# A change to a kernel

A Trainium2 kernel in raw Bass. Each change is traced through the code before it is run; then its result is given, and at the end why.

## The inputs

From the reference program:

~~~python
D_MODEL = 1024
BATCH = 1
SEQ = 512
DEPTH = 2
N_MEM = 256
XA_HEADS = 4
XA_HD = D_MODEL // XA_HEADS
W_A = D_MODEL
H_A = 8
HD_A = W_A // H_A
CONV_A = 4
C_RG = 8.0
W_B = D_MODEL // 2
POOL_WINDOWS = (2, 4, 8, 16)
G_B = len(POOL_WINDOWS)
HD_B = W_B // G_B
IN_AB = 2 * W_A + W_B
OUT_AB = W_A + W_B
CONV_C = 31
D_FF = 3 * D_MODEL
CONV_F = 3
EPS = 1e-6
N_EVEN = (DEPTH + 1) // 2
N_ODD = DEPTH // 2
DEPTH_2 = 1
GRID_W = 64
HEAD_DIM = 64
RWKV_HEADS = 8
RWKV_WIDTH = RWKV_HEADS * HEAD_DIM
DECAY_RANK = 64
ICLR_RANK = 64
GATE_RANK = 128
NA_HEADS = 8
NA_WIDTH = NA_HEADS * HEAD_DIM
NA_MAX_WIN_ROWS = 8
NA_WIN_COLS = 16
N_GROUPS = 4
EXPERTS_PER_GROUP = 8
N_EXPERTS = N_GROUPS * EXPERTS_PER_GROUP
D_EXPERT = 256
TOP_K_IN_GROUP = 2
RMS_EPS = 1e-6
GN_EPS = 64e-5
NEG_INF = -1e30
RWKV_COLS = 3 * RWKV_WIDTH + 2 * DECAY_RANK + 2 * ICLR_RANK + GATE_RANK
NA_COLS = 3 * NA_WIDTH
GATE_COLS = 2 * D_MODEL
IN_COLS = RWKV_COLS + NA_COLS + GATE_COLS
def setup_inputs(seed=0):
    out = dict(first_inputs(seed))
    for name, value in second_inputs(seed + 1).items():
        if name != "x":
            out[name + "_2"] = value
    return out
def setup_inputs(seed=0):
    import zlib
    import numpy as np
    out = dict(_drawn_inputs(seed))
    spreads = {}
    factors = {'a_gate_x_b': 4.694,
     'a_gate_a_b': 8.0,
     'c_b_pw1': 3.386,
     'c_ln_b': 3.149,
     'xa_norm': 4.07,
     'xa_mem_norm': 2.908,
     'lnx_g_2': 2.937,
     'lnx_b_2': 6.447,
     'q_gain_2': 8.0,
     'k_gain_2': 8.0,
     'rpb_2': 7.654,
     'b_gate_2': 8.0,
     'b_router_group_2': 46.943,
     'b_router_expert_2': 3.135}
    for name, (base, spread) in spreads.items():
        noise = np.random.default_rng([zlib.crc32(name.encode()), seed]).standard_normal(out[name].shape)
        drawn = base * np.exp(spread * noise) if base else spread * noise
        out[name] = __import__('jax').numpy.asarray(drawn.astype(out[name].dtype))
    for name, factor in factors.items():
        out[name] = (out[name] * factor).astype(out[name].dtype)
    return out
~~~

## The kernel

This version passes the check below. Parts that the changes do not touch are left out, as marked.

~~~python
from contextlib import ExitStack
import numpy as np
import concourse.bass as bass
from concourse import mybir
F32 = mybir.dt.float32
F32R = mybir.dt.float32r
U8 = mybir.dt.uint8
U32 = mybir.dt.uint32
ALU = mybir.AluOpType
ACT = mybir.ActivationFunctionType
AX_X = mybir.AxisListType.X
P = 128
D = 1024
S = 512
KT = D // P
# ... lines 16 to 25 left out
GRID_W = 64
HEAD = 64
RW = 512
WIN_COLS = 16
N_GROUPS, PER_GROUP = 4, 8
N_EXPERTS = N_GROUPS * PER_GROUP
D_EXPERT = 256
CHUNK = 64
SPARE = 2 * S // P - 1
BLOCKS = N_EXPERTS + SPARE
WIDE, ROWS_AHEAD = 4, 3
# ... lines 37 to 57 left out
    at, n = {}, 0
    for key, _, _ in _vector_names():
        at[key] = n
# ... lines 61 to 63 left out
        at[key] = n
        n += taps * width // P
    for key in ("q_gain", "k_gain"):
        at[key] = n
# ... lines 68 to 90 left out
def _consts():
# ... lines 92 to 103 left out
    c["ones"] = np.ones((P, P))
    c["seg8"] = np.broadcast_to((np.arange(32) % 8 != 0), (P, 32))
    c["seg4"] = np.broadcast_to((np.arange(16) % 4 != 0), (P, 16))
    return {k: np.ascontiguousarray(v, np.float32) for k, v in c.items()}
def _rwkv_consts():
    p = np.arange(P)
    t, s = p[:, None] % CHUNK, np.arange(CHUNK)[None, :]
    c = {"ident2": t == s}
    c["strict0"], c["incl0"] = t > s, t >= s
    c["strict1"], c["incl1"] = t < s, t <= s
    c["reset"] = np.broadcast_to(np.arange(S) % CHUNK != 0, (P, S))
# ... lines 115 to 126 stand in the diff
    masks = []
    for l in range(LEVELS):
        half = 1 << l
        block = (t // (2 * half) == s // (2 * half)) & (t // half > s // half)
        masks += [block, (t // (2 * half) == s // (2 * half)) & (t // half < s // half)]
    return np.ascontiguousarray(np.stack(masks, axis=1).astype(np.float32))
def _places(arrays):
    at, n = {}, 0
    for k, v in arrays.items():
        at[k] = (n, v.shape[1])
        n += v.shape[1]
    return at, n
class Line:
    counting = True
    def __init__(self, sem, step=1):
        self.sem, self.step, self.count, self.value = sem, step, 0, {}
    def mark(self, *event):
        self.count += self.step
        assert self.value.get(event, self.count) == self.count, event
        self.value[event] = self.count
        return self.sem, self.step
    def at(self, *event):
        return self.sem, (self.value.get(event, self.step) if Line.counting else self.value[event])
    def now(self):
        return self.sem, self.count
class Counting:
    def matmul(self, *args, **kw):
        return self
    transpose = activation = tensor_tensor = scalar_tensor_tensor = tensor_scalar = tensor_copy = matmul
    tensor_reduce = tensor_tensor_scan = copy_predicated = reciprocal = memset = matmul
    dma_start = indirect_dma_start = matmul
    def then_inc(self, *args):
        return self
# ... lines 160 to 166 stand in the diff
        lines.append(Line(stack.enter_context(nc.semaphore(name)), step))
        return lines[-1]
    def dma_line(name):
        return line(name, 16)
    def sb(ctx, name, shape, dt=F32):
        return ctx.enter_context(nc.sbuf_tensor(name, shape, dt))
    RAW, SLOTS = 2, 3
    x = sb(stack, "x", [P, KT, S])
    square = sb(stack, "square", [P, 2, S])
# ... lines 176 to 183 left out
    def const(name):
        a, n = c_at[name]
        return cst[:, a:a + n]
    def vcol(name, i=0):
        return vec[:, col[name] + i:col[name] + i + 1]
# ... lines 189 to 191 left out
    place = {what: n for n, what in enumerate(plan)}
# ... lines 193 to 223 left out
                m["square"] = sb(inner, f"xa{l}_square", [P, 2, N_MEM])
# ... lines 225 to 247 left out
    STAGES = 6
# ... lines 249 to 269 left out
            one = {m: sb(ph, f"rw_{m}{d}", [P, S]) for m in ("A", "B", "K", "Bh", "Kh")}
# ... lines 271 to 286 left out
    second_half = ExitStack()
    ring2 = open_ring(second_half, "_2")
    with ExitStack() as ph:
# ... lines 290 to 293 left out
    with ExitStack() as ph:
        e_rcol = sb(ph, "e_rstd_col", [P, 4])
        e_rb = sb(ph, "e_router_b", [P, 36])
        ec_at, n_ec = _places(_expert_consts())
# ... lines 298 to 309 stand in the diff
        return ring1 if n < mixers_at else ring2
    def unit(n, cols):
        return [ring(n)[part][n % SLOTS][:, :].rearrange("p (k c) -> p k c", c=cols) for part in ("hi", "lo")]
# ... lines 313 to 346 left out
    pe_e, act_e, dve_e = line("pe_experts"), line("act_experts"), line("dve_experts")
    e_const_load = dma_line("e_loads")
    RAWS = RAW + WIDE
# ... lines 350 to 356 stand in the diff
    gather_dma = [dma_line(f"e_gather{t}") for t in range(4)]
    out_store = [dma_line(f"out_store{i}") for i in range(2)]
    bank_turn, bank_of, bank_freed = [0], {}, [None] * 7
    def take_bank(T, name, freed_by, *event):
        b = bank_turn[0] % 7
        assert bank_of.get(name, b) == b, name
        bank_turn[0] += 1
        if bank_freed[b]:
            T.wait_ge(*bank_freed[b][0].at(*bank_freed[b][1]))
        bank_freed[b] = (freed_by, event)
        bank_of[name] = b
        return bank[b]
    def held(*name):
        return bank[bank_of[name]]
# ... lines 371 to 399 left out
    def matmul(T, out_ap, lhsT, rhs, first=True, last=True):
        return T.matmul(out_ap, lhsT, rhs, start=first, stop=last, skip_group_check=True)
# ... lines 402 to 405 left out
    def project(T, n, cols, c, acts, tiles, b, done, event, ready=None, width=S, rest=None):
# ... lines 407 to 417 left out
    def stt(V, out_ap, in0, scalar, in1, op0, op1):
        return V.scalar_tensor_tensor(out=out_ap, in0=in0, scalar=scalar, in1=in1, op0=op0, op1=op1)
    def ts(V, out_ap, a, s1, s2, op0, op1=None):
        return V.tensor_scalar(out_ap, a, s1, None, op0) if s2 is None else V.tensor_scalar(out_ap, a, s1, s2, op0, op1)
    NORMS = ["ab_norm", "xa_norm0", "f_norm0", "c_norm", "xa_norm1", "f_norm1", None, "norm1_g", "norm2_g"]
# ... lines 423 to 429 left out
    def act_norm_tile(A, i, j, x_ready, xg_free=None, square_free=None):
        A.wait_ge(*x_ready)
        if i == 6:
# ... lines 433 to 435 left out
            A.activation(xg_of(7)[0][:, j, :], x[:, j, :], ACT.Identity, scale=both_gains[:, j:j + 1]).then_inc(
# ... lines 437 to 441 left out
            A.activation(gained[j % 2], x[:, j, :], ACT.Square, scale=vcol("final", j)).then_inc(
                *act_norm.mark(7, "square", j))
        elif NORMS[i] is not None:
            if xg_free:
                A.wait_ge(*xg_free)
            A.activation(xg_of(i)[0][:, j, :], x[:, j, :], ACT.Identity,
                         scale=vcol(NORMS[i], j)).then_inc(*act_norm.mark(i, "hi", j))
# ... lines 449 to 452 left out
        A.activation(square[:, j % 2, :], x[:, j, :], ACT.Square).then_inc(*act_norm.mark(i, "square", j))
# ... lines 454 to 463 left out
    def pool_norm_sums(G, i, beside=None):
        if i:
            G.wait_ge(*pe_norm.at(i - 1, "sum"))
        for j in range(KT):
            if beside and j % 2 == 0:
                beside(G, j // 2)
            if i == 6 and j == 1:
                G.wait_ge(*act_norm.at(7, "square", 1))
                G.tensor_tensor(gained_sum, gained[0], gained[1], ALU.add).then_inc(*pool_norm.mark(7, "sum", 1))
            elif i == 6 and 1 < j < KT - 1:
                G.wait_ge(*act_norm.at(7, "square", j))
                G.wait_ge(*pool_norm.at(7, "sum", j - 1))
                G.tensor_tensor(gained_sum, gained_sum, gained[j % 2], ALU.add).then_inc(*pool_norm.mark(7, "sum", j))
            if j == 1:
                G.wait_ge(*act_norm.at(i, "square", 1))
                G.tensor_tensor(square_sum_of(i), square[:, 0, :], square[:, 1, :], ALU.add).then_inc(
                    *pool_norm.mark(i, "sum", 1))
            elif 1 < j < KT - 1:
                G.wait_ge(*act_norm.at(i, "square", j))
# ... lines 483 to 500 left out
    def normed(i):
        return dve_norm.at(i, "rstd")
    def pe_out(T, units, cols, acts, tiles, done, tag, i=None, ready=None, opened=None, after=None):
# ... lines 504 to 515 left out
    def act_out(A, units, cols, added, tag, i, xg_free, square_free, beside=None, after=None, taken=0):
# ... lines 517 to 528 left out
    def dve_out(V, units, cols, done, added, tag, i=None, bias=None, beside=None, after=None, taken=0):
# ... lines 530 to 672 left out
        A.activation(decay_e, decay_s, ACT.Exp, scale=-1.0).then_inc(*act_ab.mark("decay_exp"))
    def act_mixer(A):
        def head(h):
# ... lines 676 to 679 left out
            A.activation(ab_xr[:, h % 2, :], ab_zr[:, h % 2, :], ACT.Identity, scale=ab_tap(h)(CONV_A - 1),
                         bias=vcol("a_conv_b", h)).then_inc(*act_ab.mark("xr", h))
# ... lines 682 to 772 left out
    def dve_mixer(V):
# ... lines 774 to 797 left out
        def pool(g):
            u = src = pool_u[g]
            for st in range(g + 1):
                dst = pool_scratch[g][(g - st) % 2]
# ... lines 802 to 917 left out
    def act_xa_mem(A, l, u):
        m = xa[l]
        for k in (2 * u, 2 * u + 1):
            A.wait_ge(*memory_free(l))
            A.wait_ge(*mem_load[k % 2].at(l, k))
            A.activation(m["m_hi"][:, k, :], xa_mem[:, k % 2, :], ACT.Identity,
                         scale=vcol(f"xa_mem_norm{l}", k)).then_inc(*act_xa.mark(l, "m_hi", k))
# ... lines 925 to 965 left out
    def act_xa_begin(A, l):
        act_take(A, place[(f"wk{l}", 0)])
        A.wait_ge(*pe_xa.at(l, "mem_sum"))
        A.activation(xa_m_rstd[:, :], held(l, "mem_sum")[:, 0:N_MEM], ACT.Sqrt, scale=1.0 / D,
                     bias=const("eps")).then_inc(*act_xa.mark(l, "m_root"))
# ... lines 971 to 980 left out
    def pe_xa_stage(T, l):
# ... lines 982 to 987 left out
        def values(u):
# ... lines 989 to 991 left out
            for t in range(2):
                b = take_bank(T, (l, "v", u, t), dve_xa, l, "v", u, t)
                rows = slice(t * P, (t + 1) * P)
# ... lines 995 to 1055 left out
    def act_xa_stage(A, l):
# ... lines 1057 to 1059 left out
        for h in range(XA_HEADS):
            act_take(A, place[(f"wv{l}", h)])
            for pair in range(2):
# ... lines 1063 to 1067 left out
                for u in range(2):
                    A.activation(m["p"][:, pair, u, :], sc[:, u, :], ACT.Exp, scale=XA_HD ** -0.5,
                                 bias=st[:, 2 + u:3 + u], accum_out=st[:, 4 + u:5 + u]).then_inc(
# ... lines 1071 to 1158 left out
    def act_ffn(A, l):
        m, i = ffn[l], f_norm_before(l)
        for p in range(3):
            for j in range(KT):
# ... lines 1163 to 1165 left out
                A.activation(m["g"][:, s, :], m["z"][:, s, :], ACT.Identity, scale=f_tap(l, ch)(CONV_F - 1),
                             bias=vcol(f"f_dw_b{l}", ch)).then_inc(*act_f.mark(l, "g", ch))
# ... lines 1168 to 1430 left out
    def act_second(A):
# ... lines 1432 to 1456 left out
        for m in range(2 * KT):
# ... lines 1458 to 1461 left out
            A.activation(p_stage[:, i % STAGES, :], p_stage[:, i % STAGES, :], ACT.Sigmoid,
                         bias=vcol("b_gate", m)).then_inc(*act_p.mark("out", i))
    def dve_second(V):
# ... lines 1465 to 1471 left out
        for s, (name, u, c, mu) in enumerate(p_shifts):
            dst, z = shift_target(s), p_shift[:, s % 2, :]
# ... lines 1474 to 1496 left out
        for t in range(4):
            dve_take(V, place[("na_qk", t)])
            for c in range(2):
                i = P_QK + 2 * t + c
                dst = p_stage[:, i % STAGES, :]
# ... lines 1502 to 1518 left out
    def side_by_side(quarter, tail, attention):
# ... lines 1520 to 1523 left out
        heads, others, running, begun, step = [attention()], [], [], 0, 0
# ... lines 1525 to 1549 left out
    def blocks(b, n):
# ... lines 1551 to 1612 left out
    def pe_mixers(T):
# ... lines 1614 to 1627 left out
        def direction(t, d):
# ... lines 1629 to 1633 left out
            rows, cols = slice(d * HEAD, (d + 1) * HEAD), slice(t * P, (t + 1) * P)
# ... lines 1635 to 1645 left out
            def products(name, lhs, rhs, freed_by, freed):
                for q in range(2):
                    b = take_bank(T, (name, t, d, q), freed_by, freed, t, q)
                    for i in range(4):
                        for e in range(2):
                            rows, c = half_rows(q ^ e), half_rows(2 * i + e)
# ... lines 1652 to 1715 left out
            for par in range(2):
                hc = slice(par * HEAD, (par + 1) * HEAD)
                for c in range(8):
                    i, rows, b = c // 2, slice((c % 2) * HEAD, (c % 2 + 1) * HEAD), b_eo[c % 2]
# ... lines 1720 to 1815 left out
    def act_mixers(A):
# ... lines 1817 to 1896 left out
        def tail(t):
# ... lines 1898 to 1906 left out
            A.activation(rw_tail[:, 1, :], held("tail_var", t)[:, :], ACT.Sqrt, scale=1.0 / HEAD,
                         bias=const("gn_eps")).then_inc(*act_tail.mark("root", t))
# ... lines 1909 to 1936 left out
    def dve_mixers(V):
# ... lines 1938 to 1979 left out
            V.tensor_tensor(t3, t2, t0, ALU.subtract).then_inc(*done.mark("before", t))
# ... lines 1981 to 2057 left out
                V.tensor_tensor(St[:, c_next, :], held("S", t, d, step)[:, 0:HEAD], N_[:, c, :], ALU.add).then_inc(
                    *done.mark("S", t, step))
# ... lines 2060 to 2072 left out
            V.tensor_tensor(yt, yt, tz, ALU.mult).then_inc(*dve_tail.mark("normed", t))
# ... lines 2074 to 2086 left out
        def attention():
            for h in range(8):
                yield
                for qt in range(4):
                    st = na_stat[:, qt, :]
                    rows = na_bias[:, 6 - 2 * qt:14 - 2 * qt, :].rearrange("p m k -> p (m k)")
# ... lines 2093 to 2114 left out
    def pool_mixers(G):
# ... lines 2116 to 2119 left out
        def direction(t, d):
# ... lines 2121 to 2144 left out
            G.tensor_tensor(one["MT2"][:, t % 2], rconst("ident2").unsqueeze(1).to_broadcast([P, 8, HEAD]),
                            one["DC"][:, :].unsqueeze(2).to_broadcast([P, 8, HEAD]), ALU.mult).then_inc(
# ... lines 2147 to 2158 left out
        def attention():
            for h in range(8):
                for a in range(2):
                    G.wait_ge(*na_bias_load[a].at(h))
                G.tensor_tensor(na_bias[:, :, :], na_bias[:, :, :],
                                const("na_mask").unsqueeze(1).to_broadcast([P, 14, GRID_W]), ALU.add).then_inc(
# ... lines 2165 to 2174 left out
    def sp_combine(Y):
# ... lines 2176 to 2178 left out
        def load_gate(m):
            Y.dma_start(mix_gate[:, m % 4, :], p_spill[20 + m]).then_inc(*gate_reload[m % 4].mark(m))
        Y.wait_ge(*ya_store.at(3))
        Y.dma_start(mix_y[:, 0, :, :], y_spill[0]).then_inc(*y_reload[0].mark("y"))
# ... lines 2183 to 2185 left out
        Y.dma_start(mix_y[:, 1, :, :], y_spill[1]).then_inc(*y_reload[1].mark("y"))
# ... lines 2187 to 2195 left out
        Y.dma_start(x[:, :, :], x_spill).then_inc(*x_reload.mark("x"))
# ... lines 2197 to 2263 left out
    router_unit = place[("router", 0)]
    e_places = [0]
    def piece(*shape):
        n = int(np.prod(shape))
        ap = e_small[:, e_places[0]:e_places[0] + n]
        e_places[0] += n
        return ap.rearrange("p (a b) -> p a b", a=shape[0]) if len(shape) > 1 else ap
    r_logits, r_g_top = piece(4, 36), piece(4, 1)
    r_g_one, r_g_tmp, r_p_group = piece(4, 4), piece(4, 4), piece(4, 1)
# ... lines 2273 to 2288 stand in the diff
        return (3 * k - 1, 3 * k) if k else (0, 1)
    def down_at(k):
        return 3 * k + 4 if k + 1 < BLOCKS else 3 * k + 2
# ... lines 2292 to 2304 left out
    def sp_load_expert(Y, m):
        e, u = e_units[m]
        row = (3 * e + u) * P
        Y.dma_start(e_raws[m % RAWS], expert_rows[row:row + P, :]).then_inc(*e_raw_load[m % RAWS].mark(m))
# ... lines 2309 to 2313 left out
    def sp_experts(Y):
        Y.wait_ge(*normed(8))
        Y.dma_start(e_c[:, :], econsts).then_inc(*e_const_load.mark("constants"))
        Y.dma_start(e_rb[:, :], router_b).then_inc(*e_const_load.mark("bias"))
# ... lines 2318 to 2330 stand in the diff
                for m in gate_at(k):
                    sp_use(Y, m)
            if k >= 1:
                sp_use(Y, down_at(k - 1))
                Y.wait_ge(*act_e.at("y", k - 1))
# ... lines 2336 to 2341 left out
        Y.wait_ge(*out_store[0].at(2))
        Y.wait_ge(*out_store[1].at(3))
    def pe_rows_of_tile(T, j):
# ... lines 2345 to 2351 stand in the diff
        for half in range(2):
            b = take_bank(T, ("turn", k, half), dve_e, "h_lo", k, half)
            for c in range(4):
                kt = 4 * half + c
                mm = T.transpose(b[:, c * P:(c + 1) * P], e_h_row[:, k % ROWS_AHEAD, kt * P:(kt + 1) * P],
                                 const("ident"))
            mm.then_inc(*pe_e.mark("turn", k, half))
    def pe_gate_up(T, k):
        i = k % 2
        b = take_bank(T, ("e_gate", k), dve_e, "he", k)
        for half, m in enumerate(gate_at(k)):
# ... lines 2363 to 2370 left out
            mm.then_inc(*pe_e.mark("gate", k, half))
    def pe_turn_he(T, k):
# ... lines 2373 to 2376 left out
        mm.then_inc(*pe_e.mark("turn_he", k))
    def pe_down(T, k):
# ... lines 2379 to 2382 left out
        for half in range(2):
            b = take_bank(T, ("down", k, half), (act_e, dve_e)[half], "y", k)
# ... lines 2385 to 2388 left out
                mm = matmul(T, b[:, :], e_he_lo[:, i, c, :], hi[:, c, cols], False, c == 1)
            mm.then_inc(*pe_e.mark("down", k, half))
# ... lines 2391 to 2396 stand in the diff
            mm = T.transpose(b[:, t * 36:(t + 1) * 36], square[0:36, 0, t * P:(t + 1) * P], const("ident")[0:36, 0:36])
        mm.then_inc(*pe_e.mark("logits"))
        b = take_bank(T, ("e_col",), dve_e, "col")
# ... lines 2400 to 2418 stand in the diff
                pe_gate_up(T, k)
            if k + 1 < BLOCKS:
# ... lines 2421 to 2423 left out
            if k < BLOCKS:
                pe_turn_he(T, k)
        for t in range(4):
            for half in range(2):
                b = take_bank(T, ("x_row", t, half), dve_e, "out_w1", t, half)
# ... lines 2429 to 2438 stand in the diff
            A.activation(row_of(t, slice(j * P, (j + 1) * P)), held("rows", j)[:, t * P:(t + 1) * P], ACT.Copy,
                         scale=e_rcol[:, t:t + 1]).then_inc(*act_e.mark("row", j, t))
# ... lines 2441 to 2449 left out
    def act_turn_rows(A, k):
        for half in range(2):
            A.wait_ge(*pe_e.at("turn", k, half))
            if k >= 2:
                A.wait_ge(*pe_e.at("gate", k - 2, 1))
            A.activation(e_h_hi[:, k % 2, 4 * half:4 * half + 4, :],
# ... lines 2456 to 2470 stand in the diff
            if k < BLOCKS:
                for m in gate_at(k):
                    act_use(A, m)
                A.wait_ge(*pe_e.at("gate", k, 1))
                if k >= 2:
                    A.wait_ge(*pe_e.at("turn_he", k - 2))
                A.activation(e_he[:, k % 2, :], held("e_gate", k)[:, 0:D_EXPERT], ACT.Silu).then_inc(
                    *act_e.mark("silu", k))
            if k + 1 < BLOCKS:
                act_turn_rows(A, k + 1)
            if k >= 1:
                act_use(A, down_at(k - 1))
                A.wait_ge(*pe_e.at("down", k - 1, 0))
                if k >= 3:
                    A.wait_ge(*y_store[(k - 1) % 2].at(k - 3))
                A.activation(e_y_row[:, (k - 1) % 2, 0:S], held("down", k - 1, 0)[:, :], ACT.Copy).then_inc(
                    *act_e.mark("y", k - 1))
            if k < BLOCKS:
                A.wait_ge(*pe_e.at("turn_he", k))
                A.activation(e_he_hi[:, k % 2, :, :],
                             held("turn_he", k)[:, 0:2 * P].rearrange("p (k c) -> p k c", k=2), ACT.Copy).then_inc(
                    *act_e.mark("he_hi", k))
    def per_tile(ap, n):
# ... lines 2494 to 2501 stand in the diff
        V.wait_ge(*dve_e.now())
        V.tensor_tensor_scan(flat(tmp_ap), const(seg), flat(dst), 0.0, ALU.mult, ALU.add).then_inc(
            *dve_e.mark(name, "so_far"))
        V.wait_ge(*dve_e.now())
        ts(V, tmp_ap, tmp_ap, 1.0, None, ALU.is_equal).then_inc(*dve_e.mark(name, "is_one"))
        V.wait_ge(*dve_e.now())
# ... lines 2508 to 2516 stand in the diff
        V.tensor_tensor(r_logits, held("logits")[:, 0:4 * 36].rearrange("p (t c) -> p t c", t=4),
                        e_rb[:, :].unsqueeze(1).to_broadcast([P, 4, 36]), ALU.add).then_inc(*dve_e.mark("logits"))
# ... lines 2519 to 2542 stand in the diff
        V.wait_ge(*dve_e.now())
        stt(V, r_e8, r_one1, -3e38, r_e8, ALU.mult, ALU.add).then_inc(*dve_e.mark("e8_rest"))
        V.wait_ge(*dve_e.now())
        V.tensor_reduce(r_v2, r_e8, AX_X, ALU.max).then_inc(*dve_e.mark("v2"))
# ... lines 2547 to 2615 stand in the diff
            V.tensor_tensor(e_lo_of(n)[:, :], e_raws[n % RAWS], e_hi_of(n)[:, :].bitcast(F32), ALU.subtract).then_inc(
                *e_lo.mark(n))
    def dve_turn_rows(V, k):
        for half in range(2):
            dst = slice(4 * half, 4 * half + 4)
            V.wait_ge(*act_e.at("h_hi", k, half))
            V.tensor_tensor(e_h_lo[:, k % 2, dst, :], held("turn", k, half)[:, :].rearrange("p (k c) -> p k c", k=4),
                            e_h_hi[:, k % 2, dst, :].bitcast(F32), ALU.subtract).then_inc(*dve_e.mark("h_lo", k, half))
# ... lines 2624 to 2629 stand in the diff
            if k < BLOCKS:
                for m in gate_at(k):
                    dve_use(V, m)
                V.wait_ge(*act_e.at("silu", k))
                V.tensor_tensor(e_he[:, k % 2, :], e_he[:, k % 2, :], held("e_gate", k)[:, D_EXPERT:],
                                ALU.mult).then_inc(*dve_e.mark("he", k))
            if k + 1 < BLOCKS:
                dve_turn_rows(V, k + 1)
            if k >= 1:
                dve_use(V, down_at(k - 1))
                V.wait_ge(*pe_e.at("down", k - 1, 1))
# ... lines 2641 to 2644 left out
            if k < BLOCKS:
                V.wait_ge(*act_e.at("he_hi", k))
# ... lines 2647 to 2649 left out
        for t in range(4):
            for half in range(2):
                cols = slice(half * S, (half + 1) * S)
                V.wait_ge(*pe_e.at("x_row", t, half))
                V.wait_ge(*gather_dma[t].at(1))
                if half == 0:
                    V.wait_ge(*(out_store[t % 2].at(t - 2) if t >= 2 else y_store[t % 2].at(BLOCKS - 1 - t)))
# ... lines 2657 to 2661 left out
    def pool_gather(G, dst, src, index, limit=None):
# ... lines 2663 to 2665 left out
        return G.indirect_dma_start(dst, None, src, at_rows, bounds_check=limit, oob_is_err=False)
    def pool_load_rows(G, k):
        if k >= ROWS_AHEAD:
            G.wait_ge(*pe_e.at("turn", k - ROWS_AHEAD, 1))
        pool_gather(G, e_h_row[:, k % ROWS_AHEAD, :], h_rows, e_table[:, e_order[k]:e_order[k] + 1]).then_inc(
            *row_load[k % ROWS_AHEAD].mark(k))
    def pool_use(G, m):
        for n in loads_at(m):
            e, u = e_units[n]
            if e >= N_EXPERTS:
                G.wait_ge(*e_lo.at(n - RAWS))
                pool_gather(G, e_raws[n % RAWS], expert_rows, e_w_index[:, e - N_EXPERTS, u:u + 1],
# ... lines 2678 to 2693 stand in the diff
            pool_load_rows(G, ROWS_AHEAD)
        for k in range(BLOCKS + 1):
            if k < BLOCKS:
                for m in gate_at(k):
                    pool_use(G, m)
            if k + 1 + ROWS_AHEAD < BLOCKS:
                pool_load_rows(G, k + 1 + ROWS_AHEAD)
            if k >= 1:
                pool_use(G, down_at(k - 1))
        for k in (BLOCKS - 2, BLOCKS - 1):
            G.wait_ge(*y_store[k % 2].at(k))
        G.wait_ge(*e_lo.at(len(e_units) - 1))
        for t in range(4):
            for c in range(2):
                pool_gather(G, e_raws[t][:, c * D:(c + 1) * D], y_rows, e_slot[:, 4 * c + t:4 * c + t + 1]).then_inc(
# ... lines 2709 to 2773 left out
        for one in lines:
# ... lines 2775 to 2786 left out
def _unit_arrays(inp):
# ... lines 2788 to 2822 left out
    router = np.concatenate([inp["w_router_group_2"][0], inp["w_router_expert_2"][0],
                             np.zeros((D, 2 * P - 36), np.float32)], axis=1)
    w["router"] = pack(router, 2 * P)
    return np.stack([w[name][i] for name, i in _plan()])
# ... lines 2827 to 2830 left out
    return np.concatenate([gate_up, down], axis=1).reshape(-1, UNIT)
# ... lines 2832 to 2834 left out
def kernel(**inputs):
# ... lines 2836 to 2849 left out
    bias = np.stack([rpb[:, :, 63 - q:127 - q] for q in range(GRID_W)], axis=2)
    lora = np.stack([np.concatenate([inp["w_up_f_2"][0], inp["w_up_b_2"][0]]),
                     np.concatenate([inp["a_up_f_2"][0], inp["a_up_b_2"][0]]), inp["g_up_2"][0]], axis=1)
    arrays = {
# ... lines 2854 to 2865 left out
        "level_masks": _level_masks(),
        "expert_rows": _expert_rows(inp),
        "econsts": np.concatenate(list(_expert_consts().values()), axis=1),
# ... lines 2869 to 2871 left out
    args = [nc.dram_tensor(k, v.shape, mybir.dt.from_np(v.dtype), kind="ExternalInput").ap()
            for k, v in arrays.items()]
    out = nc.dram_tensor("out", (S, D), F32, kind="ExternalOutput").ap()
    spill = nc.dram_tensor("x_spill", (P, KT, S), F32, kind="Internal").ap()
    y_spill = nc.dram_tensor("y_spill", (2, P, 4, S), F32, kind="Internal").ap()
# ... lines 2877 to 2883 stand in the diff
~~~

## The check

Each version is built for the chip and then run in the instruction-level simulator with its race detector on. The run must end, and the outputs must be finite and agree with the reference within bounds. A version can fail by a data race, a semaphore race, a deadlock, NaN or inf, wrong values, a read of memory that it has not written, or a refusal by the build. The simulator fills memory that was never written with NaN and refuses most reads of bytes that still belong to an earlier tile.

## Change 1, to the kernel above

~~~diff
--- before.py
+++ after.py
@@ -115,12 +115,14 @@
     return {k: np.ascontiguousarray(v, np.float32) for k, v in c.items()}
 def _expert_consts():
     p = np.arange(P)
-    c = {"before": p[:, None] < p[None, :], "one32": np.ones((P, 32)),
+    c = {"before_less_one": (p[:, None] < p[None, :]) - 1.0, "one32": np.ones((P, 32)),
          "block": np.broadcast_to(np.arange(SPARE), (P, SPARE)),
          "expert": np.broadcast_to(np.arange(N_EXPERTS), (P, N_EXPERTS)),
          "above": np.broadcast_to(N_EXPERTS - 1.0 - np.arange(N_EXPERTS), (P, N_EXPERTS)),
          "row": p[:, None] + P * np.arange(3)[None, :],
-         "token": p[:, None] + P * np.arange(4)[None, :]}
+         "token": p[:, None] + P * np.arange(4)[None, :],
+         "place": np.broadcast_to(np.arange(P), (P, P)), "block_id": np.broadcast_to(np.arange(BLOCKS), (P, BLOCKS)),
+         "tile_seg": np.broadcast_to(np.arange(P) % 4 != 0, (P, P))}
     return {k: np.ascontiguousarray(v, np.float32) for k, v in c.items()}
 def _level_masks():
     t, s = np.arange(P)[:, None] % CHUNK, np.arange(CHUNK)[None, :]
@@ -160,7 +162,7 @@
     def wait_ge(self, *args):
         return self
 def build(nc, stream, vectors, consts, rconsts, x_in, mem_in, gates_w, group_w, lora_w,
-          router_b, bias_na, level_masks, expert_rows, econsts, out, x_spill, y_spill, p_spill, h_rows, y_rows, slot_table):
+          router_b, bias_na, level_masks, expert_rows, econsts, out, x_spill, y_spill, p_spill, h_rows, y_rows):
     stack = ExitStack()
     lines = []
     def line(name, step=1):
@@ -298,12 +300,13 @@
         e_c = sb(ph, "e_constants", [P, n_ec])
         e_wide = sb(ph, "e_w_raw", [P, WIDE, UNIT])
         e_h_row = sb(ph, "e_h_row", [P, ROWS_AHEAD, D])
+        with ExitStack() as under:
+            e_place = sb(under, "e_at_place", [P, 8, P])
         e_h_hi, e_h_lo = sb(ph, "e_h_hi", [P, 2, KT, P], F32R), sb(ph, "e_h_lo", [P, 2, KT, P], F32R)
         e_y_row = sb(ph, "e_y_row", [P, 2, D])
         e_he = sb(ph, "e_he", [P, 2, D_EXPERT])
         e_he_hi, e_he_lo = sb(ph, "e_he_hi", [P, 2, 2, P], F32R), sb(ph, "e_he_lo", [P, 2, 2, P], F32R)
-        e_small = sb(ph, "e_routing", [P, 1408])
-        e_tok = sb(ph, "e_tokens", [P, 4], U32)
+        e_small = sb(ph, "e_routing", [P, 1424])
         e_index = sb(ph, "e_index", [P, 8 + BLOCKS + 3 * SPARE], U32)
     second_half.close()
     def ring(n):
@@ -350,7 +353,6 @@
     e_raw_load = [dma_line(f"e_raw_load{i}") for i in range(RAWS)]
     e_spare_load = [dma_line(f"e_spare_load{i}") for i in range(RAWS)]
     e_hi, e_lo = line("e_hi_rounded"), line("e_lo_left")
-    table_dma, scatter_dma = dma_line("slot_table_moved"), dma_line("table_scatter")
     h_store = dma_line("h_rows_store")
     row_load = [dma_line(f"e_row_load{i}") for i in range(ROWS_AHEAD)]
     y_store = [dma_line(f"e_y_store{i}") for i in range(2)]
@@ -2273,16 +2275,26 @@
     r_e8, r_e_tmp = piece(4, 8), piece(4, 8)
     r_v1, r_v2, r_one1, r_one2 = piece(4, 1), piece(4, 1), piece(4, 8), piece(4, 8)
     r_w1, r_w2 = piece(4, 1), piece(4, 1)
-    r_choice, r_both = [piece(4, 32), piece(4, 32)], piece(4, 32)
-    r_rank, r_quot, r_beyond, r_over = piece(4, 32), piece(4, 32), piece(4, 32), piece(4, 32)
+    r_choices, r_both = piece(2, 4 * 32), piece(32, 4)
+    r_choice = [r_choices[:, c, :].rearrange("p (t e) -> p t e", t=4) for c in range(2)]
+    r_rank, r_quot, r_beyond = piece(4, 32), piece(4, 32), piece(4, 32)
+    r_so_far = piece(32, 4)
+    r_rank_of, r_block_of = piece(8), piece(8)
+    e_spread = e_h_row[:, ROWS_AHEAD - 1, :]
+    r_over = [e_spread[:, c * 256:(c + 1) * 256] for c in range(2)]
+    r_of_block = e_spread[:, 512:512 + 8 * BLOCKS].rearrange("p (i b) -> p i b", i=8)
+    r_at_place = e_place[:, :, :]
     r_count, r_blocks, r_ended, r_begun = piece(32), piece(32), piece(32), piece(32)
-    r_slot_f, r_owner = piece(2, 4), piece(SPARE)
+    r_slot_f, r_owner = piece(8), piece(SPARE)
     e_slot, e_table = e_index[:, 0:8], e_index[:, 8:8 + BLOCKS]
     e_w_index = e_index[:, 8 + BLOCKS:8 + BLOCKS + 3 * SPARE].rearrange("p (b u) -> p b u", u=3)
-    table_rows = slot_table.rearrange("(p b) o -> p (b o)", p=P)
+    def flat(ap):
+        return ap.rearrange("p a b -> p (a b)")
     def econst(name):
         a, n = ec_at[name]
         return e_c[:, a:a + n]
+    def h_tile(j):
+        return e_place[:, 4 * j:4 * j + 4, :].rearrange("p a b -> p (a b)") if j < 2 else square[:, (j + 1) % 2, :]
     def row_of(t, cols):
         return (e_y_row if t < 2 else e_h_row)[:, t % 2, cols]
     def gate_at(k):
@@ -2318,13 +2330,9 @@
         Y.wait_ge(*w_lo.at(router_unit))
         for m in range(RAWS):
             sp_load_expert(Y, m)
-        Y.wait_ge(*dve_e.at("table_zero"))
-        Y.dma_start(table_rows, e_table).then_inc(*table_dma.mark("cleared"))
         Y.wait_ge(*act_e.at("row", KT - 1, 3))
         for t in range(4):
             Y.dma_start(h_rows[t * P:(t + 1) * P, :], row_of(t, slice(0, D))).then_inc(*h_store.mark(t))
-        Y.wait_ge(*scatter_dma.at(1, 3))
-        Y.dma_start(e_table, table_rows).then_inc(*table_dma.mark("table"))
         y_rows_at = y_rows.rearrange("(p b) d -> p b d", b=BLOCKS)
         for k in range(BLOCKS + 1):
             if k < BLOCKS:
@@ -2345,7 +2353,7 @@
         T.wait_ge(*act_e.at("h", j))
         b = take_bank(T, ("rows", j), act_e, "row", j, 3)
         for t in range(4):
-            mm = T.transpose(b[:, t * P:(t + 1) * P], square[:, j % 2, t * P:(t + 1) * P], const("ident"))
+            mm = T.transpose(b[:, t * P:(t + 1) * P], h_tile(j)[:, t * P:(t + 1) * P], const("ident"))
         mm.then_inc(*pe_e.mark("rows", j))
     def pe_turn_rows(T, k):
         T.wait_ge(*row_load[k % ROWS_AHEAD].at(k))
@@ -2391,6 +2399,8 @@
     def pe_experts(T):
         b = take_bank(T, ("router",), dve_e, "z")
         project(T, router_unit, 2 * P, 0, ring2["xg"], range(KT), b, pe_e, ("router",), xg_ready(8))
+        for j in range(2):
+            pe_rows_of_tile(T, j)
         b = take_bank(T, ("logits",), dve_e, "logits")
         T.wait_ge(*dve_e.at("z"))
         for t in range(4):
@@ -2400,19 +2410,21 @@
         for t in range(4):
             mm = matmul(T, b[:, t:t + 1], rstd[0:1, t * P:(t + 1) * P], const("ident")[0:1, 0:1])
         mm.then_inc(*pe_e.mark("col"))
-        for j in range(KT):
+        for j in range(2, 6):
             pe_rows_of_tile(T, j)
-        b = take_bank(T, ("ranks",), dve_e, "rank")
-        T.wait_ge(*dve_e.at("both"))
+        b = take_bank(T, ("ranks",), dve_e, "rank_in_block")
+        T.wait_ge(*dve_e.at("so_far"))
         T.wait_ge(*e_const_load.at("bias"))
-        for t in range(4):
-            o = b[:, t * 32:(t + 1) * 32]
-            for u in range(t):
-                matmul(T, o, const("ones"), r_both[:, u, :], u == 0, False)
-            matmul(T, o, econst("before"), r_both[:, t, :], t == 0, True)
-        for t in range(4):
-            mm = matmul(T, b[:, P:P + 32], const("ones"), r_both[:, t, :], t == 0, t == 3)
-        mm.then_inc(*pe_e.mark("ranks"))
+        matmul(T, b[:, 0:P], econst("before_less_one"), flat(r_both), True, False)
+        matmul(T, b[:, 0:P], const("ones"), flat(r_so_far), False, True)
+        matmul(T, b[:, P:P + 32], const("ones"), r_so_far[:, :, 3]).then_inc(*pe_e.mark("ranks"))
+        for j in range(6, KT):
+            pe_rows_of_tile(T, j)
+        b = take_bank(T, ("table",), dve_e, "table")
+        T.wait_ge(*dve_e.at("of_block"))
+        for i in range(8):
+            mm = matmul(T, b[:, 0:BLOCKS], r_at_place[:, i, :], r_of_block[:, i, :], i == 0, i == 7)
+        mm.then_inc(*pe_e.mark("table"))
         pe_turn_rows(T, 0)
         for k in range(BLOCKS + 1):
             if k < BLOCKS:
@@ -2429,10 +2441,13 @@
                 for c in range(4):
                     mm = T.transpose(b[:, c * P:(c + 1) * P], x[:, 4 * half + c, t * P:(t + 1) * P], const("ident"))
                 mm.then_inc(*pe_e.mark("x_row", t, half))
+    def act_h_tile(A, j):
+        if j >= 4:
+            A.wait_ge(*pe_e.at("rows", j - 2))
+        elif j == 3:
+            A.wait_ge(*pe_e.at("logits"))
+        A.activation(h_tile(j), x[:, j, :], ACT.Identity, scale=vcol("norm2_g", j)).then_inc(*act_e.mark("h", j))
     def act_rows_of_tile(A, j):
-        i = j % 2
-        A.wait_ge(*(pe_e.at("rows", j - 2) if j >= 2 else pe_e.at("logits")))
-        A.activation(square[:, i, :], x[:, j, :], ACT.Identity, scale=vcol("norm2_g", j)).then_inc(*act_e.mark("h", j))
         A.wait_ge(*pe_e.at("rows", j))
         A.wait_ge(*dve_e.at("col"))
         for t in range(4):
@@ -2456,15 +2471,15 @@
                          held("turn", k, half)[:, :].rearrange("p (k c) -> p k c", k=4), ACT.Copy).then_inc(
                 *act_e.mark("h_hi", k, half))
     def act_experts(A):
-        A.wait_ge(*normed(8))
-        A.wait_ge(*dve_e.at("g_less"))
+        for j in range(4):
+            act_h_tile(A, j)
+        for j in range(KT):
+            act_rows_of_tile(A, j)
+            if j + 4 < KT:
+                act_h_tile(A, j + 4)
+        A.wait_ge(*dve_e.at("v_less"))
         A.activation(r_g_tmp, r_g_tmp, ACT.Exp).then_inc(*act_e.mark("g_exp"))
-        for j in range(4):
-            act_rows_of_tile(A, j)
-        A.wait_ge(*dve_e.at("v_less"))
         A.activation(r_w2, r_w2, ACT.Exp).then_inc(*act_e.mark("w2_exp"))
-        for j in range(4, KT):
-            act_rows_of_tile(A, j)
         A.wait_ge(*h_store.at(3))
         act_turn_rows(A, 0)
         for k in range(BLOCKS + 1):
@@ -2494,8 +2509,6 @@
         return ap.to_broadcast([P, 4, n])
     def over_tiles(ap):
         return ap.unsqueeze(1).to_broadcast([P, 4, 32])
-    def flat(ap):
-        return ap.rearrange("p a b -> p (a b)")
     def dve_first_of(V, name, dst, values, top, n, seg, tmp_ap):
         V.wait_ge(*dve_e.now())
         V.tensor_tensor(dst, values, per_tile(top, n), ALU.is_equal).then_inc(*dve_e.mark(name, "equal"))
@@ -2508,9 +2521,6 @@
         V.tensor_tensor(dst, dst, tmp_ap, ALU.mult).then_inc(*dve_e.mark(name, "first"))
     def dve_choose(V):
         V.wait_ge(*normed(8))
-        V.memset(e_table, 0).then_inc(*dve_e.mark("table_zero"))
-        V.wait_ge(*e_const_load.at("bias"))
-        V.tensor_copy(e_tok[:, :], econst("token")).then_inc(*dve_e.mark("ids"))
         V.wait_ge(*pe_e.at("router"))
         V.tensor_tensor(square[:, 0, :], held("router")[:, :], rstd[:, :], ALU.mult).then_inc(*dve_e.mark("z"))
         V.wait_ge(*pe_e.at("logits"))
@@ -2519,24 +2529,17 @@
         V.wait_ge(*pe_e.at("col"))
         V.tensor_copy(e_rcol[:, :], held("e_col")[:, 0:4]).then_inc(*dve_e.mark("col"))
         gl, el = r_logits[:, :, 0:4], r_logits[:, :, 4:36]
+        of_group = r_g_one.unsqueeze(3).to_broadcast([P, 4, 4, 8])
         V.wait_ge(*dve_e.at("logits"))
         V.tensor_reduce(r_g_top, gl, AX_X, ALU.max).then_inc(*dve_e.mark("g_top"))
         dve_first_of(V, "g_one", r_g_one, gl, r_g_top, 4, "seg4", r_g_tmp)
         V.wait_ge(*dve_e.now())
         V.tensor_tensor(r_g_tmp, gl, per_tile(r_g_top, 4), ALU.subtract).then_inc(*dve_e.mark("g_less"))
-        V.wait_ge(*act_e.at("g_exp"))
-        V.tensor_reduce(r_p_group, r_g_tmp, AX_X, ALU.add).then_inc(*dve_e.mark("g_sum"))
+        by_group = r_over[0][:, 0:P].rearrange("p (t g e) -> p t g e", t=4, g=4)
+        V.tensor_tensor(by_group, el.rearrange("p t (g e) -> p t g e", g=4), of_group, ALU.mult).then_inc(
+            *dve_e.mark("e_of_group"))
         V.wait_ge(*dve_e.now())
-        V.reciprocal(r_p_group, r_p_group).then_inc(*dve_e.mark("p_group"))
-        for g in range(N_GROUPS):
-            dst = r_e8 if g == 0 else r_e_tmp
-            if g:
-                V.wait_ge(*dve_e.now())
-            V.tensor_tensor(dst, el[:, :, 8 * g:8 * g + 8], per_tile(r_g_one[:, :, g:g + 1], 8), ALU.mult).then_inc(
-                *dve_e.mark("e_of_group", g))
-            if g:
-                V.wait_ge(*dve_e.now())
-                V.tensor_tensor(r_e8, r_e8, r_e_tmp, ALU.add).then_inc(*dve_e.mark("e8", g))
+        V.tensor_reduce(r_e8, by_group.rearrange("p t g e -> p t e g"), AX_X, ALU.add).then_inc(*dve_e.mark("e8"))
         V.wait_ge(*dve_e.now())
         V.tensor_reduce(r_v1, r_e8, AX_X, ALU.max).then_inc(*dve_e.mark("v1"))
         dve_first_of(V, "one1", r_one1, r_e8, r_v1, 8, "seg8", r_e_tmp)
@@ -2547,69 +2550,97 @@
         dve_first_of(V, "one2", r_one2, r_e8, r_v2, 8, "seg8", r_e_tmp)
         V.wait_ge(*dve_e.now())
         V.tensor_tensor(r_w2, r_v2, r_v1, ALU.subtract).then_inc(*dve_e.mark("v_less"))
+        for c, one in enumerate((r_one1, r_one2)):
+            V.tensor_tensor(r_choice[c].rearrange("p t (g e) -> p t g e", g=4),
+                            one.unsqueeze(2).to_broadcast([P, 4, 4, 8]), of_group, ALU.mult).then_inc(
+                *dve_e.mark("choice", c))
+        V.wait_ge(*dve_e.now())
+        V.tensor_tensor(r_both.rearrange("p e t -> p t e"), r_choice[0], r_choice[1], ALU.add).then_inc(*dve_e.mark("both"))
+        V.wait_ge(*dve_e.now())
+        V.tensor_tensor_scan(flat(r_so_far), econst("tile_seg"), flat(r_both), 0.0, ALU.mult, ALU.add).then_inc(
+            *dve_e.mark("so_far"))
+    def dve_weights(V):
         V.wait_ge(*act_e.at("w2_exp"))
+        V.tensor_reduce(r_p_group, r_g_tmp, AX_X, ALU.add).then_inc(*dve_e.mark("g_sum"))
         ts(V, r_w1, r_w2, 1.0, None, ALU.add).then_inc(*dve_e.mark("w_sum"))
-        V.wait_ge(*dve_e.now())
+        V.wait_ge(*dve_e.at("g_sum"))
+        V.reciprocal(r_p_group, r_p_group).then_inc(*dve_e.mark("p_group"))
+        V.wait_ge(*dve_e.at("w_sum"))
         V.reciprocal(r_w1, r_w1).then_inc(*dve_e.mark("w_inv"))
         V.wait_ge(*dve_e.now())
         V.tensor_tensor(r_w1, r_w1, r_p_group, ALU.mult).then_inc(*dve_e.mark("w1"))
         V.wait_ge(*dve_e.now())
         V.tensor_tensor(r_w2, r_w2, r_w1, ALU.mult).then_inc(*dve_e.mark("w2"))
     def dve_place_rows(V):
-        for c, one in enumerate((r_one1, r_one2)):
-            for g in range(N_GROUPS):
-                V.tensor_tensor(r_choice[c][:, :, 8 * g:8 * g + 8], one, per_tile(r_g_one[:, :, g:g + 1], 8),
-                                ALU.mult).then_inc(*dve_e.mark("choice", c, g))
-        V.wait_ge(*dve_e.now())
-        V.tensor_tensor(r_both, r_choice[0], r_choice[1], ALU.add).then_inc(*dve_e.mark("both"))
+        count = held("ranks")[:, P:P + 32]
+        rank = held("ranks")[:, 0:P].rearrange("p (e t) -> p t e", t=4)
         V.wait_ge(*pe_e.at("ranks"))
-        V.tensor_copy(r_count, held("ranks")[:, P:P + 32]).then_inc(*dve_e.mark("count"))
-        V.tensor_copy(r_rank, held("ranks")[:, 0:P].rearrange("p (t e) -> p t e", t=4)).then_inc(*dve_e.mark("rank"))
-        V.wait_ge(*dve_e.at("count"))
-        ts(V, r_blocks, r_count, float(P + 1), None, ALU.is_ge).then_inc(*dve_e.mark("blocks", 1))
-        V.wait_ge(*dve_e.at("rank"))
-        ts(V, r_quot, r_rank, float(P), None, ALU.is_ge).then_inc(*dve_e.mark("quot", 1))
-        V.wait_ge(*dve_e.now())
-        V.tensor_copy(r_beyond, r_quot).then_inc(*dve_e.mark("beyond"))
+        ts(V, r_beyond, rank, float(P), None, ALU.is_ge).then_inc(*dve_e.mark("beyond"))
+        ts(V, r_blocks, count, float(P + 1), None, ALU.is_ge).then_inc(*dve_e.mark("blocks", 1))
         for m in range(2, 4):
-            stt(V, r_blocks, r_count, float(m * P + 1), r_blocks, ALU.is_ge, ALU.add).then_inc(
+            V.wait_ge(*dve_e.at("beyond" if m == 2 else "quot2"))
+            stt(V, r_quot, rank, float(m * P), r_beyond if m == 2 else r_quot, ALU.is_ge, ALU.add).then_inc(
+                *dve_e.mark(f"quot{m}"))
+            V.wait_ge(*dve_e.at("blocks", m - 1))
+            stt(V, r_blocks, count, float(m * P + 1), r_blocks, ALU.is_ge, ALU.add).then_inc(
                 *dve_e.mark("blocks", m))
-            V.wait_ge(*dve_e.at("beyond" if m == 2 else "quot2"))
-            stt(V, r_quot, r_rank, float(m * P), r_quot, ALU.is_ge, ALU.add).then_inc(*dve_e.mark(f"quot{m}"))
-            V.wait_ge(*dve_e.at("blocks", m))
+        V.wait_ge(*dve_e.at("quot3"))
+        stt(V, r_rank, r_quot, -float(P), rank, ALU.mult, ALU.add).then_inc(*dve_e.mark("rank_in_block"))
+        V.wait_ge(*dve_e.at("blocks", 3))
         V.tensor_tensor_scan(r_ended, econst("one32"), r_blocks, 0.0, ALU.mult, ALU.add).then_inc(*dve_e.mark("ended"))
-        V.wait_ge(*dve_e.now())
+        V.wait_ge(*dve_e.at("rank_in_block"))
+        V.tensor_tensor(r_over[0].rearrange("p (c n) -> p c n", c=2), r_choices,
+                        flat(r_rank).unsqueeze(1).to_broadcast([P, 2, P]), ALU.mult).then_inc(
+            *dve_e.mark("rank_if_chosen"))
+        V.wait_ge(*dve_e.at("ended"))
         V.tensor_tensor(r_begun, r_ended, r_blocks, ALU.subtract).then_inc(*dve_e.mark("begun"))
-        V.wait_ge(*dve_e.now())
+        V.wait_ge(*dve_e.at("rank_if_chosen"))
+        V.tensor_reduce(r_rank_of, r_over[0].rearrange("p (i e) -> p i e", i=8), AX_X, ALU.add).then_inc(
+            *dve_e.mark("rank_of"))
+        V.wait_ge(*dve_e.at("begun"))
         V.tensor_tensor(r_begun, r_begun, econst("above"), ALU.add).then_inc(*dve_e.mark("spare_at"))
-        stt(V, r_rank, r_quot, -float(P), r_rank, ALU.mult, ALU.add).then_inc(*dve_e.mark("rank_in_block"))
-        V.wait_ge(*dve_e.now())
+        V.wait_ge(*dve_e.at("rank_of"))
+        V.tensor_tensor(r_at_place, r_rank_of.unsqueeze(2).to_broadcast([P, 8, P]),
+                        econst("place").unsqueeze(1).to_broadcast([P, 8, P]), ALU.is_equal).then_inc(
+            *dve_e.mark("at_place"))
+        V.wait_ge(*dve_e.at("spare_at"))
         V.tensor_tensor(r_quot, r_quot, over_tiles(r_begun), ALU.add).then_inc(*dve_e.mark("spare_block"))
         V.wait_ge(*dve_e.now())
         V.tensor_tensor(r_quot, r_quot, r_beyond, ALU.mult).then_inc(*dve_e.mark("if_beyond"))
         V.wait_ge(*dve_e.now())
         V.tensor_tensor(r_quot, r_quot, over_tiles(econst("expert")), ALU.add).then_inc(*dve_e.mark("block_at"))
         V.wait_ge(*dve_e.now())
-        stt(V, r_rank, r_rank, float(BLOCKS), r_quot, ALU.mult, ALU.add).then_inc(*dve_e.mark("slots"))
+        V.tensor_tensor(r_over[1].rearrange("p (c n) -> p c n", c=2), r_choices,
+                        flat(r_quot).unsqueeze(1).to_broadcast([P, 2, P]), ALU.mult).then_inc(
+            *dve_e.mark("block_if_chosen"))
+        V.wait_ge(*dve_e.now())
+        V.tensor_reduce(r_block_of, r_over[1].rearrange("p (i e) -> p i e", i=8), AX_X, ALU.add).then_inc(
+            *dve_e.mark("block_of"))
+        V.wait_ge(*dve_e.now())
+        V.tensor_tensor(r_of_block, r_block_of.unsqueeze(2).to_broadcast([P, 8, BLOCKS]),
+                        econst("block_id").unsqueeze(1).to_broadcast([P, 8, BLOCKS]), ALU.is_equal).then_inc(
+            *dve_e.mark("is_block"))
+        V.wait_ge(*dve_e.now())
         for c in range(2):
-            V.wait_ge(*dve_e.now())
-            V.tensor_tensor(r_over, r_choice[c], r_rank, ALU.mult).then_inc(*dve_e.mark("chosen", c))
-            V.wait_ge(*dve_e.now())
-            V.tensor_reduce(r_slot_f[:, c, :], r_over, AX_X, ALU.add).then_inc(*dve_e.mark("slot_f", c))
+            half = r_of_block[:, 4 * c:4 * c + 4, :]
+            V.tensor_tensor(half, half, econst("token").unsqueeze(2).to_broadcast([P, 4, BLOCKS]), ALU.mult).then_inc(
+                *dve_e.mark("of_block") if c else dve_e.mark("of_block_0"))
+        stt(V, r_slot_f, r_rank_of, float(BLOCKS), r_block_of, ALU.mult, ALU.add).then_inc(*dve_e.mark("slot_f"))
         V.wait_ge(*dve_e.now())
-        V.tensor_copy(e_slot, r_slot_f.rearrange("p c t -> p (c t)")).then_inc(*dve_e.mark("slot"))
-        sq3 = square[:, 0, 0:SPARE * 32].rearrange("p (b e) -> p b e", b=SPARE)
-        V.wait_ge(*pe_e.at("rows", KT - 2))
-        V.tensor_tensor(sq3, econst("block").unsqueeze(2).to_broadcast([P, SPARE, 32]),
+        V.tensor_copy(e_slot, r_slot_f).then_inc(*dve_e.mark("slot"))
+        owners = r_over[0][:, 0:SPARE * 32].rearrange("p (b e) -> p b e", b=SPARE)
+        V.tensor_tensor(owners, econst("block").unsqueeze(2).to_broadcast([P, SPARE, 32]),
                         r_ended.unsqueeze(1).to_broadcast([P, SPARE, 32]), ALU.is_ge).then_inc(*dve_e.mark("owners"))
         V.wait_ge(*dve_e.now())
-        V.tensor_reduce(r_owner, sq3, AX_X, ALU.add).then_inc(*dve_e.mark("owner"))
+        V.tensor_reduce(r_owner, owners, AX_X, ALU.add).then_inc(*dve_e.mark("owner"))
         V.wait_ge(*dve_e.now())
         ts(V, r_owner, r_owner, 3.0 * P, None, ALU.mult).then_inc(*dve_e.mark("owner_row"))
         V.wait_ge(*dve_e.now())
         for u in range(3):
             V.tensor_tensor(e_w_index[:, :, u], r_owner, econst("row")[:, u:u + 1].to_broadcast([P, SPARE]),
                             ALU.add).then_inc(*dve_e.mark("w_index", u))
+        V.wait_ge(*pe_e.at("table"))
+        V.tensor_copy(e_table, held("table")[:, 0:BLOCKS]).then_inc(*dve_e.mark("table"))
     def dve_use(V, m):
         for n in unit_splits(m):
             V.wait_ge(*e_hi.at(n))
@@ -2624,6 +2655,7 @@
     def dve_experts(V):
         dve_choose(V)
         dve_place_rows(V)
+        dve_weights(V)
         V.wait_ge(*h_store.at(3))
         dve_turn_rows(V, 0)
         for k in range(BLOCKS + 1):
@@ -2678,16 +2710,8 @@
                             3 * P * N_EXPERTS - 1).then_inc(*e_spare_load[n % RAWS].mark(n))
     def pool_experts(G):
         G.wait_ge(*normed(8))
-        G.wait_ge(*table_dma.at("cleared"))
-        G.wait_ge(*dve_e.at("slot"))
-        for c in range(2):
-            for t in range(4):
-                G.indirect_dma_start(slot_table, bass.IndirectOffsetOnAxis(
-                    ap=e_slot[:, 4 * c + t:4 * c + t + 1], axis=0), e_tok[:, t:t + 1], None).then_inc(
-                    *scatter_dma.mark(c, t))
         G.wait_ge(*h_store.at(3))
-        G.wait_ge(*table_dma.at("table"))
-        G.wait_ge(*dve_e.at("w_index", 2))
+        G.wait_ge(*dve_e.at("table"))
         for k in range(ROWS_AHEAD):
             pool_load_rows(G, k)
         if ROWS_AHEAD < BLOCKS:
@@ -2877,7 +2901,6 @@
     p_spill = nc.dram_tensor("p_spill", (40, P, S), F32, kind="Internal").ap()
     h_rows = nc.dram_tensor("h_rows", (S, D), F32, kind="Internal").ap()
     y_rows = nc.dram_tensor("y_rows", (P * BLOCKS, D), F32, kind="Internal").ap()
-    slot_table = nc.dram_tensor("slot_table", (P * BLOCKS, 1), U32, kind="Internal").ap()
-    build(nc, *args, out, spill, y_spill, p_spill, h_rows, y_rows, slot_table)
+    build(nc, *args, out, spill, y_spill, p_spill, h_rows, y_rows)
     r = run_bass_kernel_spmd(nc, [arrays], core_ids=[0])
     return np.asarray(r.results[0]["out"])[None]
~~~

### Trace

**1. Hunks in order.**
- `_expert_consts`: `before` becomes `before_less_one`; adds `place` (128), `block_id` (39) and `tile_seg` (128).
- `build` signature, the two DMA lines and the DRAM tensor: `slot_table`, `table_dma` and `scatter_dma` go.
- Allocation: `e_place` [P,8,P] is allocated in a nested stack that closes before `e_h_hi`; `e_tok` goes; `e_small` goes from 1408 to 1424.
- Pieces: new `r_choices`, `r_so_far`, `r_rank_of`, `r_block_of`; `r_over` and `r_of_block` are views of `e_h_row` slot 2; adds `h_tile`.
- `sp_experts`: the clearing and reloading of the table go.
- `pe_pe_rows_of_tile` / `pe_experts`: source is `h_tile(j)`; rows 0-1 come before the logits, 2-5 before ranks, 6-7 after; ranks are 3 matmuls; a new `table` group has 8.
- ACT: `act_h_tile` is split off; waits on `normed(8)` and `g_less` go; both Exps come last.
- `dve_choose`: the memset, `V.wait_ge(*e_const_load.at("bias"))` and the `e_tok` copy go; group selection is one product and a reduce; choices, `both` and `so_far` move in.
- `dve_weights` is new; `dve_place_rows` is rewritten; Pool waits for `table`.

(The first name in the PE line is `pe_rows_of_tile`.)

**2. Space and shapes.** SPARE = 2·512/128 − 1 = 7 and BLOCKS = 39. Pieces: 184 through `r_p_group`, 248 with e8 and tmp, 320 with v/one, 328 with the weights, 584 with choices, 712 with both, 1096 with rank/quot/beyond, 1224 with so_far, 1240, then 1368 with the four 32s, and 1383 at the end. That fits 1424. `e_spread` has 1024 floats: `r_over` takes 0-511 and `r_of_block` 512-823. The owners need 224 of 256. The constants grow by 295 floats, about 1.2 KiB; the SBUF total cannot be formed from the printed lines.

**3. Does `e_place` collide with `e_h_hi`?** It is 4096 bytes, laid under `e_h_hi[:,0]` if the freed space is reused. ACT writes h_tile(0) and (1) there; PE reads them in rows 0 and 1; DVE overwrites at `at_place` after `V.wait_ge(*pe_e.at("ranks"))`, and ranks follow rows 0-5 on PE. Matmuls complete in program order, as the Trainium skill says under TensorE. `act_turn_rows(A, 0)` writes `e_h_hi[:,0]` after `pe_e.at("turn", 0, 0)`, later on PE than `table`. The aliasing is ordered.

**4. `square` reuse.** h_tile(2) is `square[:,1]`, 3 is slot 0, 4 is slot 1, 5 is slot 0, 6 is slot 1, 7 is slot 0. For j=3 the line `A.wait_ge(*pe_e.at("logits"))` protects z. For j=4..7 the wait on rows j−2 names the last reader of the same slot. For j=2 there is no wait; the last reader is the norm 8 sum, and the ACT root that would wait for that sum is in omitted lines. No verdict rests on it.

**5. `e_h_row` slot 2.** `row_of` uses slots 0 and 1 for t=2 and 3 (`t % 2`). Pool's load k=2 writes slot 2 only after `G.wait_ge(*dve_e.at("table"))`, and that copy waits for the PE table group, the last reader of `r_of_block`. Closed.

**6. Banks and deadlock.** Turns from n: router n, rows0 n+1, rows1 n+2, logits n+3, e_col n+4, rows2-5 n+5..n+8, ranks n+9, rows6 n+10, rows7 n+11, table n+12. With 7 banks, rows4 needs z, rows5 needs row(0,3), ranks needs row(1,3), rows6 needs DVE logits, rows7 needs col and table needs row(2,3). ACT runs h0-h3, row0, h4, row1, h5, row2, h6, row3, h7. Row0 and row1 precede what needs them. ACT's rows need `col`, which DVE gives before any ACT result is asked of it. DVE's path to `so_far` no longer needs an Exp, and `table` needs h7 only. No cycle: the Exps wait for `v_less`, and `dve_weights` comes after `table`.

**7. Rank arithmetic.** `(before − 1)·both` gives the earlier tokens in tile t minus that tile's total; adding ones·so_far, the inclusive tile sum, gives earlier tiles plus earlier tokens. Column 3 of `r_so_far` gives the count. The second `start` in the bank clears bits, not data, and the first group is finished. Layout (e t) is viewed as t e in `rank`; `r_rank` and `r_choices` are both (t e). The table sums token·at_place·of_block; each filled slot has one token, and the empty ones get 0. Values agree.

**8. Who orders the constants' arrival for DVE?** SP issues, after `normed(8)`, `Y.dma_start(e_c[:, :], econsts)` and `Y.dma_start(e_rb[:, :], router_b)`, marked on `e_const_load` with values 16 and 32. Formerly DVE held `V.wait_ge(*e_const_load.at("bias"))` before everything in `dve_choose`. Now the sequence is: wait normed(8), wait router, z, wait `pe_e.at("logits")`, then `V.tensor_tensor(r_logits, ..., e_rb[:, :]...)`. The printed lines of `dve_choose` are complete here; no other wait stands between.

**9. Is the wait replaced transitively?** PE up to `logits` waits for xg of norm 8, `act_e.at("h", j)` for rows 0 and 1, and `dve_e.at("z")`. ACT's h0, h1 wait for no DMA. PE's `T.wait_ge(*e_const_load.at("bias"))` stands before the ranks, after `logits`. The router weights come through another DMA semaphore, loaded before the router unit was split; SP's wait on `w_lo` orders SP, not DVE. Nothing carries the completion of `e_rb` to DVE. A DMA's data is known landed only at its full semaphore count, per the Trainium skill's DMA page. So the DMA write and DVE read of `e_rb` are unordered.

**10. A second read of the same kind.** `V.tensor_tensor_scan(flat(r_so_far), econst("tile_seg"), ...)` reads `e_c` before `so_far` is marked, while PE's bias wait comes beside its wait for `so_far` and precedes only `ranks`. DVE learns of the load first at `pe_e.at("ranks")`. Later reads (`one32`, `above`, `place`) are covered through that.

**11. Remaining: weights.** Pool and the output take `r_w1`, `r_w2` after `dve_weights` in DVE order; g_sum waits `w2_exp`, which follows g_exp on ACT. No fault appears.

**12. Weighing.** The missing order on `e_rb` holds on every schedule, even if several microseconds of router matmuls usually cover the load. `tile_seg` is the second case. The expected first failure is the race detector reporting the DMA write of `e_rb` against DVE's bias add.

Verdict before the run: it fails with a data race (chance of passing: 5 in 100).

### Result

The version failed with a data race.

~~~text
RaceCondition: Single-core race (core 0)
READ(e_router_b) without proper synchronization with prior op WRITE(e_router_b) that updates e_loads to 32, but this READ only waited on e_loads >= 0. The prior op is SDMA packets on HWDGE queue of SP (qSPDynamicHW) engines 0,1,2,3,4,5,6,7,8,9,10,11,12,13,14,15 (#309 on engine 0).
Prior Instruction I-26198 :  SP DMACopy out=[dt.float32@e_router_b_set:[[36, 128], [1, 36]]] in=[dt.float32@router_b_set:[[36, 128], [1, 36]]] queue=qSPDynamicHW mode=Copy oob_is_err=True cce_op=AluOpType.bypass single_packet=False ant_dge_precooked=True  update:S[e_loads]+=16
Current Instruction I-24170 : DVE TensorTensor wait:S[pe_experts]>=4 out=[dt.float32@e_routing_set:[[1424, 128], [1, 144]]] in=[dt.float32@bank6_set:[[512, 128], [1, 144]], dt.float32@e_router_b_set:[[36, 128], [0, 4], [1, 36]]] op=AluOpType.add  update:S[dve_experts]++1
~~~

## Trying a fix

Step 8 found the `e_router_b` race: I-26198 raises `e_loads` to 32, while I-24170 waits only on `pe_experts` >= 4. Step 10's `tile_seg` read has the same gap. One DVE wait for "bias", before the logits add, must cover both loads.

~~~diff
--- before.py
+++ after.py
@@ -2525,4 +2525,5 @@
         V.tensor_tensor(square[:, 0, :], held("router")[:, :], rstd[:, :], ALU.mult).then_inc(*dve_e.mark("z"))
         V.wait_ge(*pe_e.at("logits"))
+        V.wait_ge(*e_const_load.at("bias"))
         V.tensor_tensor(r_logits, held("logits")[:, 0:4 * 36].rearrange("p (t c) -> p t c", t=4),
                         e_rb[:, :].unsqueeze(1).to_broadcast([P, 4, 36]), ALU.add).then_inc(*dve_e.mark("logits"))
~~~

The count 32 needs all increments of both loads, so `e_rb` and `e_c` have landed before the add and the later `tile_seg` scan. SP issues both after `normed(8)` and before anything that needs a DVE routing result, so the wait closes no cycle. No space or bank turn changes. What remains is a fault that the race hid, such as the reuse of `square` or of `e_h_row` slot 2, or a wrong value in the new table; the trace's ordering makes these unlikely. Chance of passing: 88 in 100.

The patched version passed the check.

The run confirms that one restored wait removes the reported race and that nothing else fails in the simulator; the patched version was not run on a chip. It cures the fault. Waiting for 32 also covers `e_c`, which the bias add does not read but the `tile_seg` scan does. What it gives up is only that DVE may be held at the logits add until both loads have landed; every part of change 1 stays except the missing wait.

## Why change 1 failed

Change 1 deleted `V.wait_ge(*e_const_load.at("bias"))` together with the `e_tok` copy below it, but that wait had also protected the bias add and whatever DVE read from `e_c` later. The deciding rule is in the Trainium skill's DMA page: only the full completion count shows that data has landed, and a reader in another engine must be ordered behind it. On a chip a late load would feed stale bytes to the router.

The trace in hindsight. The forecast was right, by the real cause. Steps 8 and 9 decided it.

Step 8 says the wait stood "before everything in `dve_choose`"; `V.wait_ge(*normed(8))` and `V.memset(e_table, 0)` came before it.
Step 6 says "`table` needs h7 only"; it also waits for `dve_e.at("of_block")`, and by the step's own bank count for row(2,3).
Step 11 says "Pool and the output take `r_w1`, `r_w2`"; no printed Pool line reads them, and the output lines are left out.

Step 12's "several microseconds" is a guess. Step 2's open space total was settled when change 1 built and ran; the patched version's pass settles, for the simulator, step 4's h_tile(2), which has no wait of its own. It keeps step 10's `tile_seg` read, ordered by the restored wait.

To carry over. When a removed block takes a DMA wait with it, list every later use of each buffer that semaphore covers, on that engine and on any engine that was ordered through it, and check that some other chain of waits still orders the first such use of each buffer on each engine behind its load. A wait on another engine helps only where the use is ordered after it.
